# Final down-projection pair and closing RMS norm reworked to run in two token halves

A Trainium2 kernel in raw Bass, reviewed for correctness before it was run.

## The reference

~~~python
import math
import jax, jax.numpy as jnp
from jax import lax
import numpy as np
D_MODEL = 2048
BATCH = 1
SEQ = 512
DEPTH = 1
GRID_W = 64
HEAD_DIM = 128
MIX_WIDTH = D_MODEL
NA_WIDTH = MIX_WIDTH // 2
DA_WIDTH = MIX_WIDTH - NA_WIDTH
NA_HEADS = NA_WIDTH // HEAD_DIM
DA_HEADS = DA_WIDTH // HEAD_DIM
DA_QK_DIM = HEAD_DIM // 2
NA_WIN_ROWS_MAX = 8
NA_WIN_COLS = 16
T5_BUCKETS = 32
T5_MAX_DIST = 128
D_FF = -(-8 * D_MODEL // (3 * 256)) * 256
Q_BLOCK = 128
EPS = 1e-6
PROJ_WIDTH = 3 * NA_WIDTH + 2 * DA_HEADS * 2 * DA_QK_DIM + DA_WIDTH
kernel_name = "hybrid_na_diffattn_adaln_block"
def rms_norm(x, g):
    xf = x.astype(jnp.float32)
    y = xf * lax.rsqrt(jnp.mean(xf * xf, axis=-1, keepdims=True) + EPS)
    return (y * g.astype(jnp.float32)).astype(x.dtype)
def neighbourhood_attention(q, k, v, rpb):
    B, S, H, dh = q.shape
    rows = S // GRID_W
    kr = min(NA_WIN_ROWS_MAX, rows)
    kc = NA_WIN_COLS
    qg = q.reshape(B, rows, GRID_W, H, dh)
    kg = k.reshape(B, rows, GRID_W, H, dh)
    vg = v.reshape(B, rows, GRID_W, H, dh)
    r = jnp.arange(rows)
    row_start = jnp.clip(r - kr // 2, 0, rows - kr)
    key_rows = row_start[:, None] + jnp.arange(kr)[None, :]
    k_band = kg[:, key_rows]
    v_band = vg[:, key_rows]
    cidx = jnp.arange(GRID_W)
    col_start = jnp.clip(cidx - kc // 2, 0, GRID_W - kc)
    in_win = (cidx[None, :] >= col_start[:, None]) & (cidx[None, :] < col_start[:, None] + kc)
    rel_r = key_rows - r[:, None] + NA_WIN_ROWS_MAX - 1
    rel_c = jnp.clip(cidx[None, :] - cidx[:, None], -(kc - 1), kc - 1) + NA_WIN_COLS - 1
    bias = rpb.astype(jnp.float32)[:, rel_r[:, None, :, None], rel_c[None, :, None, :]]
    s = jnp.einsum('brqhd,brjkhd->bhrqjk', qg, k_band).astype(jnp.float32) * (dh ** -0.5)
    s = s + bias[None]
    s = jnp.where(in_win[:, None, :], s, -jnp.inf)
    p = jax.nn.softmax(s.reshape(B, H, rows, GRID_W, kr * GRID_W), axis=-1)
    p = p.reshape(B, H, rows, GRID_W, kr, GRID_W).astype(v.dtype)
    o = jnp.einsum('bhrqjk,brjkhd->brqhd', p, v_band)
    return o.reshape(B, S, H * dh)
def t5_bucket(rel):
    nb = T5_BUCKETS // 2
    ret = jnp.where(rel > 0, nb, 0)
    n = jnp.abs(rel)
    max_exact = nb // 2
    nf = jnp.maximum(n, 1).astype(jnp.float32)
    large = max_exact + (jnp.log(nf / max_exact) / math.log(T5_MAX_DIST / max_exact)
                         * (nb - max_exact)).astype(jnp.int32)
    large = jnp.minimum(large, nb - 1)
    return ret + jnp.where(n < max_exact, n, large)
def differential_attention(q, k, v, t5_table, lam):
    B, S, H, _, dq = q.shape
    nblk = S // Q_BLOCK
    kpos = jnp.arange(S)
    q_blocks = jnp.moveaxis(q.reshape(B, nblk, Q_BLOCK, H, 2, dq), 1, 0)
    starts = jnp.arange(nblk) * Q_BLOCK
    table = t5_table.astype(jnp.float32)
    scale = dq ** -0.5
    def block_fn(args):
        qb, start = args
        qpos = start + jnp.arange(Q_BLOCK)
        bias = jnp.transpose(table[t5_bucket(kpos[None, :] - qpos[:, None])], (2, 0, 1))
        s = jnp.einsum('bqhmd,bkhmd->bhmqk', qb, k).astype(jnp.float32) * scale
        s = s + bias[None, :, None]
        p = jax.nn.softmax(s, axis=-1)
        a = (p[:, :, 0] - lam * p[:, :, 1]).astype(v.dtype)
        return jnp.einsum('bhqk,bkhd->bqhd', a, v)
    o = lax.map(block_fn, (q_blocks, starts))
    return jnp.moveaxis(o, 0, 1).reshape(B, S, H, v.shape[-1])
def setup_inputs(seed: int = 0) -> dict:
    key = jax.random.key(seed)
    ks = jax.random.split(key, 20)
    f32 = jnp.float32
    D = D_MODEL
    nrm = lambda k, shape, s: jax.random.normal(k, shape, f32) * s
    return {
        "x": nrm(ks[0], (BATCH, SEQ, D), 1.0),
        "c": nrm(ks[1], (BATCH, D), 1.0),
        "w_ada": nrm(ks[2], (DEPTH, D, 6 * D), 0.5 * D ** -0.5),
        "b_ada": nrm(ks[3], (DEPTH, 6 * D), 0.01),
        "norm1_g": 1.0 + nrm(ks[4], (DEPTH, D), 0.02),
        "w_in": nrm(ks[5], (DEPTH, D, PROJ_WIDTH), D ** -0.5),
        "na_rpb": nrm(ks[6], (DEPTH, NA_HEADS, 2 * NA_WIN_ROWS_MAX - 1, 2 * NA_WIN_COLS - 1), 0.5),
        "na_out_g": 1.0 + nrm(ks[7], (DEPTH, NA_WIDTH), 0.02),
        "da_lambda": nrm(ks[8], (DEPTH, 4, DA_QK_DIM), 0.1),
        "da_subln_g": 1.0 + nrm(ks[9], (DEPTH, HEAD_DIM), 0.02),
        "t5_table": nrm(ks[10], (T5_BUCKETS, DA_HEADS), 0.5),
        "w_out": nrm(ks[11], (DEPTH, MIX_WIDTH, D), MIX_WIDTH ** -0.5),
        "norm2_g": 1.0 + nrm(ks[12], (DEPTH, D), 0.02),
        "w_gate": nrm(ks[13], (DEPTH, D, D_FF), D ** -0.5),
        "w_up": nrm(ks[14], (DEPTH, D, D_FF), D ** -0.5),
        "w_down": nrm(ks[15], (DEPTH, D_FF, D), D_FF ** -0.5),
        "final_g": 1.0 + nrm(ks[16], (D,), 0.02),
    }
def reference(x, c, w_ada, b_ada, norm1_g, w_in, na_rpb, na_out_g, da_lambda, da_subln_g,
              t5_table, w_out, norm2_g, w_gate, w_up, w_down, final_g):
    B, S, D = x.shape
    cs = jax.nn.silu(c)
    o1 = NA_WIDTH
    o2 = o1 + NA_WIDTH
    o3 = o2 + NA_WIDTH
    o4 = o3 + DA_HEADS * 2 * DA_QK_DIM
    o5 = o4 + DA_HEADS * 2 * DA_QK_DIM
    for layer in range(DEPTH):
        mod = cs @ w_ada[layer] + b_ada[layer]
        sh1, sc1, g1, sh2, sc2, g2 = jnp.split(mod, 6, axis=-1)
        h = rms_norm(x, norm1_g[layer]) * (1 + sc1[:, None]) + sh1[:, None]
        proj = h @ w_in[layer]
        na_q = proj[..., :o1].reshape(B, S, NA_HEADS, HEAD_DIM)
        na_k = proj[..., o1:o2].reshape(B, S, NA_HEADS, HEAD_DIM)
        na_v = proj[..., o2:o3].reshape(B, S, NA_HEADS, HEAD_DIM)
        da_q = proj[..., o3:o4].reshape(B, S, DA_HEADS, 2, DA_QK_DIM)
        da_k = proj[..., o4:o5].reshape(B, S, DA_HEADS, 2, DA_QK_DIM)
        da_v = proj[..., o5:].reshape(B, S, DA_HEADS, HEAD_DIM)
        na_o = rms_norm(neighbourhood_attention(na_q, na_k, na_v, na_rpb[layer]), na_out_g[layer])
        lam_init = 0.8 - 0.6 * math.exp(-0.3 * layer)
        lp = da_lambda[layer].astype(jnp.float32)
        lam = jnp.exp(jnp.sum(lp[0] * lp[1])) - jnp.exp(jnp.sum(lp[2] * lp[3])) + lam_init
        da_o = differential_attention(da_q, da_k, da_v, t5_table, lam)
        da_o = (rms_norm(da_o, da_subln_g[layer]) * (1.0 - lam_init)).reshape(B, S, DA_WIDTH)
        mix = jnp.concatenate([na_o, da_o], axis=-1) @ w_out[layer]
        x = x + g1[:, None] * mix
        h2 = rms_norm(x, norm2_g[layer]) * (1 + sc2[:, None]) + sh2[:, None]
        ff = (jax.nn.silu(h2 @ w_gate[layer]) * (h2 @ w_up[layer])) @ w_down[layer]
        x = x + g2[:, None] * ff
    return rms_norm(x, final_g)
_drawn_inputs = setup_inputs
def setup_inputs(seed=0):
    import zlib
    import numpy as np
    out = dict(_drawn_inputs(seed))
    spreads = {}
    factors = {'b_ada': 3.978,
     'norm1_g': 8.0,
     'na_out_g': 8.0,
     'da_lambda': 5.745,
     'da_subln_g': 8.0,
     't5_table': 2.825,
     'norm2_g': 8.0,
     'final_g': 2.906}
    for name, (base, spread) in spreads.items():
        noise = np.random.default_rng([zlib.crc32(name.encode()), seed]).standard_normal(out[name].shape)
        drawn = base * np.exp(spread * noise) if base else spread * noise
        out[name] = __import__('jax').numpy.asarray(drawn.astype(out[name].dtype))
    for name, factor in factors.items():
        out[name] = (out[name] * factor).astype(out[name].dtype)
    return out
~~~

## The kernel before

This version passed the check below.

Parts that the change does not touch are left out, as marked.

~~~python
import math
from contextlib import ExitStack
import numpy as np
import concourse.bass as bass
from concourse import mybir
from concourse.alu_op_type import AluOpType as ALU
F32 = mybir.dt.float32
F32R = mybir.dt.float32r
ACT = mybir.ActivationFunctionType
AX = mybir.AxisListType
P = 128
D = 2048
S = 512
KT = D // P
QB = S // P
NH = 16
NAH = 8
GW = 64
WIN = 16
RR, RC = 15, 31
GR = S // GW
TC = GW // QB
SUB = 8
SW = SUB * GR
NSUB = GW // SUB
NA_FROM = (5, 3, 1, 0)
NA_WIDTH = (3, 4, 4, 3)
NA_SKIP = (0, 0, 0, SW)
FF = 5632
FT = FF // P
CH = 4
FC = FT // CH
HALF = KT // 2
PW = HALF * P
PH = 7
HS = S // 2
NPL = 4
FS = FT - NPL
NF = 7
PLAIN0 = (0, FT - 2 * PH)
ST0 = 2 * PH
UPDATES = 3
EPS = 1e-6
LAM_INIT = 0.8 - 0.6 * math.exp(-0.3 * 0)
BIG = 1e30
LAG = 1
BW = 2 * (NAH - 1) * GW
RAW_A, RAW_B = 6, 4
FIRST = 2
KA, KB = 8, 6
ROWS = (2, 1, 1, 2, 1, 1, 2, 1, 1, 2, 1, 1)
NK = KA + KB
# ... lines 53 to 55 left out
AO = 8
ADA = {"na4": (6, -6), "da4": (4, 48 - 4 * (NAH + 1)), "da6": (4, 48 - 4 * (NAH + 1))}
ADA_O = 72
MIX_POOL = 12
# ... lines 60 to 62 left out
SHIFT = 4 * HALF
SD0 = DOWN0 + SHIFT
PD2 = SD0 + NF * HALF
PCOLS = PH * P
ORDER = ((0, 0), (0, 1), (1, 0), (1, 1))
BY_HALF = ((1, 0), (1, 1), (0, 0), (0, 1))
BY_TILE = ((0, 0), (1, 0), (0, 1), (1, 1))
RAW_OF = {(0, 0): 0, (0, 1): 2, (1, 0): 3, (1, 1): 1}
GRP0 = NH + KT // 2
PAD = 64
SPLIT_NO = {"A11": 0, "A22": 2, "S3": 3, "S2": 4, "S1": 5, "A12": 6, "S4": 8}
FORM_SLOT = {"A11": 0, "A22": 1, "S2": 0, "S3": 3, "S1": 4, "A12": 1, "S4": 3}
FIRST_SLOT = {"A11": 0, "A22": 4, "A12": 3, "S3": 1, "S2": 0, "S1": 4, "S4": 4}
FIRST_NO = {"A22": -1, "A12": 0, "A11": 3, "S3": 4, "S2": 5, "S1": 6, "S4": 8}
FORM_RAW = {"A11": 0, "A22": 3, "S2": 3, "S3": 0, "S1": 2, "A12": 1, "S4": 1}
# ... lines 78 to 82 left out
def layer(nc, x, c, w_ada, b_ada, norm1_g, w_first, w_in, rpb, na_g, lam_p, sub_g, t5, w_out, norm2_g, w_gu, w_down,
          final_g, out):
    ctx = ExitStack()
    with ctx:
        def sb(name, cols, dt=F32, parts=P):
            return ctx.enter_context(nc.sbuf_tensor(name, [parts, cols], dt))
        def sem(name):
            return ctx.enter_context(nc.semaphore(name))
        def bank(name):
            return ctx.enter_context(nc.psum_tensor(name, [P, S], F32))
        h_at = (nc.sbuf_base + 31) // 32 * 32
        H = sb("H", 2 * KT * S, F32R)
        H_hi, H_lo = H[:, 0:KT * S], H[:, KT * S:2 * KT * S]
        x_at = (nc.sbuf_base + 31) // 32 * 32
        X = sb("X", KT * S)
# ... lines 98 to 122 left out
        LINE = 128
# ... lines 124 to 130 left out
        TW = HALF * HS
# ... lines 132 to 149 left out
        PT = [[split_att[:, S * (2 * i + w):S * (2 * i + w + 1)] for w in range(2)] for i in range(2)]
# ... lines 151 to 163 left out
        rpb_d = nc.dram_tensor("rpb_d", [2 * PAD + NAH * RR * RC], F32, kind="Internal")
        t5_d = nc.dram_tensor("t5_d", [NAH, 1024], F32, kind="Internal")
        f_d = nc.dram_tensor("f_d", [FT, P, S], F32, kind="Internal")
        keys_d = nc.dram_tensor("keys_d", [NK, P, S], F32, kind="Internal")
        PS = ctx.enter_context(nc.psum_tensor("PS", [P, 2 * S], F32))
# ... lines 169 to 210 left out
        pool_sq, sq_added = sem("pool_sq"), sem("sq_added")
        na_scaled = sem("na_scaled")
        mix_hi, mix_ready, mix_ready_p = sem("mix_hi"), sem("mix_ready"), sem("mix_ready_p")
        x_new = sem("x_new")
        t_made, h2_hi = sem("t_made"), sem("h2_hi")
        mlp_ready = sem("mlp_ready")
        gated, f_made, f_hi = sem("gated"), sem("f_made"), sem("f_hi")
        t_step, t_hi, t_lo = sem("t_step"), sem("t_hi"), sem("t_lo")
        summed, p1_kept, b_kept, u_made = sem("summed"), sem("p1_kept"), sem("b_kept"), sem("u_made")
        c11_made, c12_made, c2_made, silu_made = sem("c11_made"), sem("c12_made"), sem("c2_made"), sem("silu_made")
        f_stored, f_ready = sem("f_stored"), sem("f_ready")
        early_in, f_in = [sem(f"early_in{i}") for i in range(2)], [sem(f"f_in{i}") for i in range(7)]
        e_in = [sem(f"e_in{i}") for i in range(2)]
        dve_passed, pool_passed = sem("dve_passed"), sem("pool_passed")
        y_made, y_out = sem("y_made"), sem("y_out")
        def blocks(ap):
            return ap.rearrange("p (q t) -> p q t", t=P)
        def w_parts(slot):
            if slot < 2:
                return W_hi[:, slot * PW:slot * PW + PW], W_lo[:, slot * PW:slot * PW + PW]
            return W2_hi[:, :], W2_lo[:, :]
        def form_parts(slot):
            if slot < 2:
                hi, lo = w_parts(slot)
                return hi.rearrange("p (k c) -> p k c", c=HS), lo.rearrange("p (k c) -> p k c", c=HS)
            c0 = (slot - 3) * 4 * S
            return [h[:, c0:c0 + 4 * S].rearrange("p (k c) -> p k c", c=S)[:, :, HS:S] for h in (H_hi, H_lo)]
        def raw_part(slot):
            return raw[:, slot * PW:slot * PW + PW]
        def raw_form(slot):
            return raw_part(slot).rearrange("p (k c) -> p k c", c=HS)
# ... lines 242 to 249 left out
        LAND = {"T2": T2, "T3": T3, "T4": T4, "H": (H_hi, H_lo, H_f), "T1": T1}
        IN_H = (("H", 4), ("H", 5), ("H", 6), ("H", 7))
        EARLY = (("T4", 0), ("T4", 1), ("T4", 2), ("T4", 3), ("T2", 0), ("T2", 1), ("T2", 2), ("T2", 3)) + IN_H\
            + (("T3", 0), ("T3", 1))
        LATE = tuple(("H", k) for k in (8, 9, 10, 11, 12, 13, 14, 0, 4, 5, 6, 7, 1, 2))
        LAST = (("T2", 0), ("T2", 1), ("T2", 2), ("T2", 3), ("T3", 0), ("T3", 1), ("T3", 2), ("T3", 3)) + IN_H\
            + (("T1", 0), ("T1", 1))
        HOMES = {"early": EARLY, "late": LATE, "last": LAST}
        ENDING = [(i, h, b) for h in (1, 0) for i in (HALF - 2, HALF - 1) for b in range(2)]
        def ending_no(n):
            return SD0 - 7 + n + 2 * (n >= 6)
        MOVED = tuple(j for j in range(2 * PH) if EARLY[j] != LATE[j])
        def f_home(where, j):
            name, k = where[j]
            return [a[:, k * S:k * S + S] for a in LAND[name]]
        RUNS = [("early", 0, 4), ("early", 4, 8), ("early", 8, 12), ("early", 12, 14),
# ... lines 266 to 271 left out
        def load_f(eng, r, n_used):
            kind, j0, j1 = RUNS[r]
            n = j1 - j0
            t0 = {"early": 0, "late": 0, "b1": ST0, "b2": ST0 + HALF, "last": PLAIN0[1]}[kind] + j0
            eng.wait_ge(used, n_used)
            eng.wait_ge(f_stored, 16 * (t0 + n))
            src = f_d.ap()[t0:t0 + n].rearrange("t p n -> p t n")
# ... lines 279 to 292 left out
        def b2_part(j):
            return [a[:, (HALF + j) * S:(HALF + j + 2) * S] for a in (H_hi, H_lo, H_f)]
        def down_no(c, i, q):
            return 4 * i + ((DOWN0, PD2)[c] + q)
        def plain_landed(slot, c, i):
            h = slot % 2
            k0, k2 = (1, 2)[h], (2, 1)[h]
            base = landings(slot, FT - 1 + GRP0)
            return 16 * k0 * i + (base + 16 * k0) if c == 0 else\
                 16 * k2 * i + (base + 16 * (k0 * HALF + HALF + k2))
        def form_landed(slot, f, shift):
            if not shift:
                return landings(slot, f + GRP0)
            return 16 * f + (landings(slot, FT - 1 + GRP0) + 16 * ((1, 2)[slot % 2] * HALF + 1 - FT))
        T_DONE = 6 * HALF
        def stage(u):
            e = (tail, gf)[u % 2]
            return e[:, 0:2 * S]
        def landings(slot, group):
            return 16 * group + 16 * (4, 4, 4, 4, 1 - NK, 1 - NK)[slot]
        SUM_PE = (5, 7, 9, 11, 13, 15)
        SUM_DVE = tuple(k for k in range(KT) if k not in SUM_PE)
        KEY_SLOTS = (0, 1, 4, 5)
        LATE_SLOTS = (2, 3, 0, 1)
        C_AFTER = (2, 3, 5, 9)
        def piece_no(p, w, each):
            return 4 * p + (HEAD0 + w) if each == 4 else 6 * p + w
        def pieces_of(p):
            return 4 if p < NK else 6
        PAIR1 = [(b, k) for k in range(HALF) for b in range(2)]
        PAIR2 = [(0, k) for k in range(HALF, HALF + LAG)]
# ... lines 324 to 326 left out
        PAIR_SRC = (0, 2, 1, 3)
        PAIR_MIX = [(0, 0), (0, 1), (1, 0), (1, 1)] + PAIR1[4:]
        def wait_before(eng, passed, what, value):
            eng.wait_ge(what, value)
            if not isinstance(value, int):
                eng.sem_inc(passed, 1)
        def backwards(ap):
            return blocks(ap)[:, :, ::-1]
        def q_tiles(ap, natural):
            if natural:
                return ap.rearrange("p (r c) -> p c r", r=GR)[:, ::-1, ::-1]
            return ap.rearrange("p (c r) -> p c r", r=GR)
        def key_subs(ap, natural):
            if natural:
                return ap.rearrange("p (r s c) -> p s r c", r=GR, s=NSUB)
# ... lines 342 to 361 left out
        def _(sp):
            def load(slot, src, cols):
                sp.dma_start(raw[:, slot * PW:slot * PW + cols], src).then_inc(raw_in[slot], 16)
            def load_head(p, w, each):
                piece = w + 2 * (each == 4 and w >= 2)
                if isinstance(p, int) and p < FIRST:
                    half, c0 = piece % 2, (3 * p + piece // 2) * P
                    sp.dma_start(blocks(raw[:, w * PW:w * PW + PW]),
                                 w_first[HALF * half:HALF * half + HALF, :, c0:c0 + P].rearrange("k p c -> p k c"))\
                        .then_inc(raw_in[w], 16)
                    return
                load(w, w_in[bass.ds(6 * p + (piece - 6 * FIRST), 1)].rearrange("a p n -> (a p) n"), PW)
            def load_key(p):
                sp.dma_start(key_land, keys_d.ap()[bass.ds(p, 1)].rearrange("a p n -> (a p) n")).then_inc(key_in, 16)
            def load_ada(half, u):
                sp.dma_start(adar[:, half * 1024:half * 1024 + 1024],
                             w_ada[bass.ds(64 + u, 1)].rearrange("a p n -> (a p) n")).then_inc(ada_in[half], 16)
            def load_mod(i):
                if i >= 4:
# ... lines 381 to 506 left out
            def load_tiles(slot, i, m0, t0, n):
                done = 0
                while done < n:
                    ch, k = divmod(t0 + done, FC)
                    some = min(n - done, FC - k)
                    sp.dma_start(raw[:, slot * PW + done * P:slot * PW + (done + some) * P],
                                 w_down[bass.ds((i + i if t0 == 0 else 2 * i) + (m0 + ch * KT), 1)].rearrange("a p n -> (a p) n")[:, k * P:(k + some) * P])\
                        .then_inc(raw_in[slot], 16)
                    done += some
            def load_plain(c, i, h, b):
# ... lines 517 to 529 left out
            for q in range(4):
                sp.wait_ge(lo_done, down_no(0, 0, q) + 1)
                load_plain(0, 1, *ORDER[q])
            with sp.Fori(2, HALF - 1) as i:
                for q in range(4):
                    sp.wait_ge(lo_done, down_no(0, i, q - 3))
                    load_plain(0, i, *BY_HALF[q])
            for n, (i, h, b) in enumerate(ENDING):
# ... lines 538 to 561 left out
            sp.wait_ge(lo_done, split_no(FT + HALF - 1, "S3", SHIFT))
            load_plain(1, 0, 0, 0)
            sp.wait_ge(lo_done, split_no(FT + HALF - 1, "S1", SHIFT))
            load_plain(1, 0, 0, 1)
            sp.wait_ge(summed, 4 * (FS + HALF))
            load_plain(1, 0, 1, 0)
            sp.wait_ge(lo_done, split_no(FT + HALF - 1, "S4", SHIFT))
            load_plain(1, 0, 1, 1)
            with sp.Fori(1, HALF - 1) as i:
                for q in range(4):
                    sp.wait_ge(lo_done, down_no(1, i, q - 3))
                    load_plain(1, i, *ORDER[q])
            for q in (0, 2, 1, 3):
                sp.wait_ge(lo_done, down_no(1, HALF - 2, 2 if q == 1 else q) + 1)
                load_plain(1, HALF - 1, *ORDER[q])
            for g in range(KT // 2):
                sp.wait_ge(y_made, 2 * g + 2)
                sp.dma_start(out[:, 2 * g * S:2 * (g + 1) * S], X[:, 2 * g * S:2 * (g + 1) * S]).then_inc(y_out, 16)
            sp.wait_ge(y_out, 16 * KT // 2)
        @block.tensor
        def _(pe):
            def tile(bank, w, j, src_hi, src_lo, k, start, stop):
                wh, wl = w[0][:, j * P:j * P + P], w[1][:, j * P:j * P + P]
                xh, xl = src_hi[:, k * S:k * S + S], src_lo[:, k * S:k * S + S]
                pe.matmul(bank[:, :], wh, xh, start=start, stop=False)
                pe.matmul(bank[:, :], wh, xl, start=False, stop=False)
                return pe.matmul(bank[:, :], wl, xh, start=False, stop=stop)
            def piece(n, slot, bank, src_hi, src_lo, kts, last_k, between=()):
                pe.wait_ge(lo_done, n + 1)
                for j, k in enumerate(kts):
                    if j in between:
                        between[j]()
                    mm = tile(bank, w_parts(slot), j, src_hi, src_lo, k, k == 0, k == last_k)
                mm.then_inc(used, 1)
            def pair(n, banks, ready, between1=(), between2=(), order1=PAIR1):
                for order, slots, n1, between in ((order1, (0, 2), n, between1), (PAIR2, (1, 2), n + 2, between2)):
                    seen = set()
                    for i, (b, k) in enumerate(order):
# ... lines 600 to 607 left out
                        if k % HALF == HALF - 1:
                            mm.then_inc(used, 1)
            def half_kts(h):
                return range(HALF * h, HALF * h + HALF)
            def scores(a, kind, q):
# ... lines 613 to 625 left out
                pe.matmul(out, qh[:, cols], kl[:, keys], start=False, stop=False)
                pe.matmul(out, ql[:, cols], kh[:, keys], start=False, stop=True).then_inc(scored, 1)
            def da_scores(a, t0, q):
                qh, ql, kh, kl = q_hi, q_lo, k_hi, k_lo
# ... lines 630 to 636 left out
                for m in range(2):
# ... lines 638 to 640 left out
                    pe.matmul(out, qh[r, cols], kl[r, :], start=False, stop=False)
                    pe.matmul(out, ql[r, cols], kh[r, :], start=False, stop=True).then_inc(scored, 1)
            def turn_v(a, kind):
                pe.wait_ge(v_out, a + 1)
# ... lines 645 to 869 left out
            with pe.Fori(NPL + 1, FT) as f:
                product_set(f)
            def down_pair(c, i, banks, banks_free, where, order=ORDER, f_wait=None):
                for q, (h, b) in enumerate(order):
                    opens, closes = (h, b) not in order[2:], (h, b) in order[2:]
                    if order == BY_TILE:
                        opens, closes = h == 0, h == 1
                    if opens:
                        banks_free(b)
                    pe.wait_ge(lo_done, down_no(c, i, q) + 1)
                    wh, wl = w_parts(q % 2)
                    for j in range(PH):
                        if f_wait and b == 0:
                            pe.wait_ge(f_ready, ready_no(f_wait, PH * h + j))
                        hi, lo = wh[:, j * P:j * P + P], wl[:, j * P:j * P + P]
                        xh, xl, _ = f_home(where, PH * h + j)
                        pe.matmul(banks[b][:, :], hi, xh, start=opens and j == 0, stop=False)
                        pe.matmul(banks[b][:, :], hi, xl, start=False, stop=False)
                        mm = pe.matmul(banks[b][:, :], lo, xh, start=False, stop=closes and j == PH - 1)
                    mm.then_inc(used, 1)
            OM = (Ob, Mb)
            def added(i, count):
                return lambda b: pe.wait_ge(x_new, 2 * i + (count - 3 + b))
            down_pair(0, 0, OM, lambda b: pe.wait_ge(u_made, 4 * FS - 3), EARLY, f_wait="early")
            down_pair(0, 1, Tb, lambda b: pe.wait_ge(u_made, 4 * FS - 3), EARLY, BY_HALF)
            pe.wait_ge(f_ready, 2 * PH + len(MOVED))
            with pe.Fori(1, HALF // 2 - 1) as j:
                down_pair(0, 2 * j, OM, added(2 * j, KT), LATE, BY_HALF)
                down_pair(0, 2 * j + 1, Tb, added(2 * j + 1, KT), LATE, BY_HALF)
            for n, (i, h, b) in enumerate(ENDING):
# ... lines 900 to 903 left out
                for j in range(PH):
# ... lines 905 to 908 left out
                    mm = pe.matmul(bank[:, :], lo, xh, start=False, stop=h == 0 and j == PH - 1, skip_group_check=True)
                mm.then_inc(used, 1)
            def down_set(f, first=False):
                pe.wait_ge(c11_made, nth(f) - 1)
# ... lines 913 to 920 left out
                if first:
                    pe.wait_ge(x_new, 2 * KT - 1)
                form(f, "S2", Tb[0], T2c, shift=SHIFT, first=first)
                pe.wait_ge(u_made, 4 * f - 4 * NPL)
                form(f, "S3", Sb[1], T3c, shift=SHIFT, first=first)
                pe.wait_ge(c12_made, 2 * f - 2 * NPL)
                form(f, "S1", Sb[0], T1c, reopen=True, shift=SHIFT, first=first)
                pe.wait_ge(p1_kept, nth(f))
                form(f, "A12", Pb[0], B21, start=False, reopen=True, low_first=True, shift=SHIFT, first=first,
                     ready=ready_no("b2", 6) if first else None)
                pe.wait_ge(c2_made, 2 * f - (2 * NPL - 2))
                form(f, "S4", Sb[0], B22, start=False, reopen=True, shift=SHIFT, first=first)
            down_set(FT, True)
            with pe.Fori(FT + 1, FT + HALF) as f:
                down_set(f)
            down_pair(1, 0, OM, lambda b: pe.wait_ge(x_new, 2 * KT + 2 * HALF - 2), LAST, f_wait="last")
            down_pair(1, 1, Tb, lambda b: pe.wait_ge(x_new, 3 * KT), LAST)
            with pe.Fori(1, HALF // 2 - 1) as j:
                down_pair(1, 2 * j, OM, added(2 * j, 3 * KT), LAST)
                down_pair(1, 2 * j + 1, Tb, added(2 * j + 1, 3 * KT), LAST)
            down_pair(1, HALF - 2, OM, added(HALF - 2, 3 * KT), LAST)
            down_pair(1, HALF - 1, Tb, added(HALF - 1, 3 * KT), LAST, BY_TILE)
            token_sum(2)
        @block.scalar
        def _(act):
            def split(n, slot, raw_slot, count, cols=PW, slot_free=2):
                act.wait_ge(raw_in[raw_slot], count)
                if slot_free:
                    act.wait_ge(used, n + (1 - slot_free))
                act.activation(w_parts(slot)[0][:, 0:cols], raw[:, raw_slot * PW:raw_slot * PW + cols],
                               ACT.Copy).then_inc(hi_done, 1)
            def split_head(p, w, each):
                split(piece_no(p, w, each), w % 2, w, landings(w, p))
            def exp(a, kind, q):
                maps = 1 if kind == "na" else 2
                for m in range(maps):
                    t = q * maps + m
                    act.wait_ge(biased, score_no(a, kind) + (t + 1))
                    e = na_scores(q) if kind == "na" else E0[q] if m == 0 else E1[q % 2]
                    act.activation(e, e, ACT.Exp, bias=nmax[:, t:t + 1], scale=-1.0, accum_out=rs[:, t:t + 1])\
                        .then_inc(exped, 1)
            def take_out(p, w, each, views, what, scale):
                act.wait_ge(used, piece_no(p, w, each) + 1)
                act.activation(*views, ACT.Copy, scale=scale).then_inc(what, 1)
            def take_q(p, each, kind):
                take_out(p, 1, each, q_views(kind, q_hi, Pb[0][:, :]), q_high, -q_scale(kind))
            def take_v4(p, kind):
                if kind == "na":
                    last = NSUB - 1
                    dst, src = key_subs(vT, False), key_subs(Pb[1][:, :], True)
                    act.wait_ge(used, piece_no(p, 3, 4) + 1)
                    act.activation(dst[:, 0], src[:, last], ACT.Copy).then_inc(v_part, 1)
                    take_out(p, 3, 4, (dst[:, 1:NSUB], src[:, 0:last]), v_out, 1.0)
                else:
                    take_out(p, 3, 4, (vT, Pb[1][:, :]), v_out, 1.0)
            def take_turned_na(a, g):
                act.wait_ge(turned, 4 * a + 2 * g + 2)
                if not isinstance(a, int) or a > 0:
                    act.wait_ge(weighed, 4 * a)
                act.activation(PN_hi[:, g * S:g * S + S], Tb[g][:, :], ACT.Copy).then_inc(t_high, 2)
            def take_turned(a, k):
                act.wait_ge(turned, 4 * a + (k + 1))
                if k >= 2 or not isinstance(a, int) or a > 0:
                    act.wait_ge(weighed, 4 * a + (k - 1))
                act.activation(PT[k % 2][0], Tb[k % 2][:, :], ACT.Copy).then_inc(t_high, 1)
            def take_v_high(a):
                act.wait_ge(v_turned, a + 1)
                act.activation(V_hi, Mb[:, :], ACT.Copy).then_inc(v_high, 1)
            def o_square(a):
                act.wait_ge(weighed, 4 * a + 4)
                act.activation(sq[:, 0:S], Ob[:, :], ACT.Square).then_inc(o_sq, 1)
            def inverse_root(width, log_sem, n, done):
                act.activation(root[:, :], Mb[:, :], ACT.Ln, bias=eps[:, 0:1], scale=1.0 / width).then_inc(log_sem, 1)
                act.wait_ge(log_sem, n)
                act.activation(rstd[:, :], root[:, :], ACT.Exp, scale=-0.5).then_inc(done, 1)
            def o_rooted(a):
                act.wait_ge(o_sum, a - (NAH - 1))
                inverse_root(P, o_log, a - (NAH - 1), o_rstd)
            def all_root(n, width):
                act.wait_ge(stat_made, n - 1) if n > 1 else act.wait_ge(sq_summed, len(SUM_PE) + 1)
                inverse_root(width, log_made, n, root_made)
            def token_root(n):
                act.wait_ge(x_new, KT if n == 3 else KT * (UPDATES + 1))
                act.activation(sq[:, 0:S], X[:, (KT - 1) * S:], ACT.Square).then_inc(last_sq, 1)
                if n == 3:
                    split_out(KT // 2, 2, 1, 3)
                act.wait_ge(stat_made, n - 1)
                inverse_root(D, log_made, n, root_made)
            def take_key(p):
                act.wait_ge(key_in, 16 * p + 16)
                act.activation(k_hi, key_land, ACT.Copy).then_inc(k_high, 1)
            def na_step4(p, pkind, a):
                split_head(p, 1, 4)
# ... lines 1014 to 1291 left out
            def t_high_down(u):
                for i, t in enumerate((T1, T3, T2, T4)):
                    act.wait_ge(t_step, T_DONE + 4 * u + 1 + i)
                    act.activation(t[0][:, u * HS:u * HS + HS], t[2][:, u * HS:u * HS + HS], ACT.Copy).then_inc(t_hi, 1)
            def split_ending(n):
                i, h, b = ENDING[n]
# ... lines 1298 to 1332 left out
            def keep_p1_down(f):
                act.wait_ge(used, form_no(f, 1, SHIFT))
                act.wait_ge(c12_made, 2 * f - 2 * NPL)
                act.activation(p1s, Pb[0][:, 0:S], ACT.Copy).then_inc(p1_kept, 1)
            def down_set(f, last=False):
                split_form(f, "S3", summed, 4 * f + (1 - 4 * NPL), form_no(f, 0, SHIFT))
# ... lines 1339 to 1357 left out
                split_loaded(f + 1, "A11", SD0 + 3, SHIFT)
                b2_high(6)
                split_form(f, "S4", summed, 4 * f + (4 - 4 * NPL), SD0 + 5, FIRST_SLOT)
                split_loaded(f + 1, "A22", SD0 + 4, SHIFT)
            first_set(FT)
            with act.Fori(FT + 1, FT + HALF - 1) as f:
                down_set(f)
            down_set(FT + HALF - 1, last=True)
            f_high("last", 0, 1, 2, 3)
            split_down(1, 0, 1, slot_free=3)
            f_high("last", 4, 5, 6, 7)
            split_down(1, 0, 2)
            f_high("last", 8, 9, 10, 11, 12, 13)
            split_down(1, 0, 3)
            split_down(1, 1, 0)
            with act.Fori(1, HALF - 1) as i:
                for q in range(1, 4):
                    split_down(1, i, q)
                split_down(1, i + 1, 0)
            for q in range(1, 4):
                split_down(1, HALF - 1, q, BY_TILE)
            act.activation(root_warm[:, :], eps[:, :], ACT.Ln)
            token_root(4)
        @block.vector
        def _(dve):
            def split(n, slot, raw_slot, cols=PW):
                dve.wait_ge(hi_done, n + 1)
                hi, lo = w_parts(slot)
                dve.tensor_tensor(lo[:, 0:cols], raw[:, raw_slot * PW:raw_slot * PW + cols], hi[:, 0:cols].bitcast(F32),
                                  ALU.subtract).then_inc(lo_done, 1)
            def split_head(p, w, each):
                split(piece_no(p, w, each), w % 2, w)
            def dot(wt, acc, count_sem):
                half = acc % 2
                dve.tensor_tensor_reduce(wt, wt, csb[:, half * 1024:half * 1024 + 1024], 1.0, 0.0, ALU.mult, ALU.add,
                                         st[:, acc:acc + 1]).then_inc(count_sem, 1)
            def ada(p, form, v):
                u, _ = ada_of(p, form)
# ... lines 1396 to 1423 left out
            def normalise(a, kind, q):
                t0 = score_no(a, kind)
                if kind == "na":
# ... lines 1427 to 1430 left out
                    e = na_scores(q)
                    dve.tensor_scalar(e, e, rr[:, q:q + 1], None, ALU.mult).then_inc(probs, 1)
                    return
                dve.wait_ge(exped, t0 + (2 * q + 2))
# ... lines 1435 to 1446 left out
            def take_v(a):
                dve.wait_ge(v_high, a + 1)
                dve.tensor_tensor(V_lo, Mb[:, :], V_hi.bitcast(F32), ALU.subtract).then_inc(v_ready, 1)
            def turned_low(a, k):
                dve.wait_ge(t_high, 4 * a + (k + 1))
                hi, lo = PT[k % 2]
                dve.tensor_tensor(lo, Tb[k % 2][:, :], hi.bitcast(F32), ALU.subtract).then_inc(turned_out, 1)
            def turned_low_na(a, g):
                dve.wait_ge(t_high, 4 * a + 2 * g + 2)
                at = slice(g * S, g * S + S)
                dve.tensor_tensor(PN_lo[:, at], Tb[g][:, :], PN_hi[:, at].bitcast(F32), ALU.subtract).then_inc(turned_out, 2)
            def q_low(a, bank, kind):
                dve.wait_ge(q_high, a + 1)
                if kind == "na":
                    lo, q, hi = q_tiles(q_lo[:, :], False), q_tiles(bank[:, :], True), q_tiles(q_hi.bitcast(F32), False)
                else:
                    lo, q, hi = blocks(q_lo[:, :]), backwards(bank[:, :]), blocks(q_hi.bitcast(F32))
                dve.scalar_tensor_tensor(lo, q, -q_scale(kind), hi, ALU.mult, ALU.subtract).then_inc(q_out, 1)
            def k_low(a, src):
                dve.wait_ge(k_high, a + 1)
# ... lines 1467 to 2154 left out
            split_down(1, 0, 3)
            def rest(i, banks):
                split_down(1, i + 1, 0)
                for b in range(2):
                    update_x(2 * i + b, banks[b], 5 * KT, down_no(1, i, 2 + b) + 1)
            def plain_pair(i, banks):
                for q in range(1, 4):
                    split_down(1, i, q)
                rest(i, banks)
            rest(0, (Ob, Mb))
            plain_pair(1, Tb)
            with dve.Fori(1, HALF // 2 - 1) as j:
                plain_pair(2 * j, (Ob, Mb))
                plain_pair(2 * j + 1, Tb)
            plain_pair(HALF - 2, (Ob, Mb))
            split_down(1, HALF - 1, 1, BY_TILE)
            split_down(1, HALF - 1, 2, BY_TILE)
            add_down(1, HALF - 1, 0, BY_TILE)
            split_down(1, HALF - 1, 3, BY_TILE)
            add_down(1, HALF - 1, 1, BY_TILE)
            token_rstd(4)
            for k in range(KT):
                xk = X[:, k * S:k * S + S]
                dve.scalar_tensor_tensor(xk, xk, gfin[:, k:k + 1], rstd[:, :], ALU.mult, ALU.mult).then_inc(y_made, 1)
        @block.gpsimd
        def _(pool):
            small = raw[0:NAH, 2 * PW:3 * PW]
            rpb_rows = raw[0:NAH, 3 * PW:3 * PW + RR * RC]
            t5_cols = raw[0:NAH, 3 * PW + S:3 * PW + S + 32]
            zeros = raw[0:1, 3 * PW + S + 32:3 * PW + S + 32 + PAD]
            pool.dma_start(rpb_rows, rpb).then_inc(tab_in, 16)
            pool.dma_start(t5_cols, t5).then_inc(tab_in, 16)
            pool.memset(small[0:NAH, :], 0.0).then_inc(tab_ready, 1)
            pool.memset(zeros, 0.0).then_inc(tab_ready, 1)
            pool.memset(ident[:, :], 0.0).then_inc(id_ready, 1)
            pool.memset(sqacc[:, :], 0.0).then_inc(acc_zero, 1)
            pool.wait_ge(tab_in, 32)
            pool.tensor_scalar(rpb_rows, rpb_rows, -1.0, None, ALU.mult).then_inc(tab_ready, 1)
            pool.tensor_scalar(t5_cols, t5_cols, -1.0, None, ALU.mult).then_inc(tab_ready, 1)
            pool.wait_ge(tab_ready, 4)
            starts = bucket_starts()
            for t in range(16):
                lo, hi = starts[t], starts[t + 1]
                behind = small[0:NAH, S - hi:S - lo]
                pool.tensor_scalar(behind, behind, t5_cols[:, t:t + 1], None, ALU.add).then_inc(tab_ready, 1)
                if t:
                    ahead = small[0:NAH, S - 1 + lo:S - 1 + hi]
                    pool.tensor_scalar(ahead, ahead, t5_cols[:, 16 + t:17 + t], None, ALU.add).then_inc(tab_ready, 1)
            pool.wait_ge(tab_ready, 35)
            pool.dma_start(t5_d.ap(), small[0:NAH, 0:1024]).then_inc(tab_out, 16)
            flat = rpb_d.ap()
            pool.dma_start(flat[PAD:PAD + NAH * RR * RC].rearrange("(h n) -> h n", h=NAH), rpb_rows).then_inc(tab_out, 16)
# ... lines 2207 to 2230 left out
            def da_bias(a):
                src = bass.AP(t5_d, 0, [[1024, NAH], [1, P], [1, BW]])
                pool.dma_start(bias, src[bass.ds(a - NAH, 1)].rearrange("a p u -> (a p) u")).then_inc(bias_in, 16)
            def add_square(k, n):
                xk = X[:, bass.ds(k * S, S)]
                pool.tensor_tensor(sq[:, S:2 * S], xk, xk, ALU.mult).then_inc(pool_sq, 1)
                pool.wait_ge(pool_sq, n + 1)
                pool.tensor_tensor(sqacc[:, :], sqacc[:, :], sq[:, S:2 * S], ALU.add).then_inc(sq_added, 1)
                pool.wait_ge(sq_added, n + 1)
            pool.wait_ge(id_ready, 2)
            pool.wait_ge(acc_zero, 1)
            for e in range(NK):
                pool.wait_ge(key_out, e + 1)
                pool.dma_start(keys_d.ap()[e], key_stage[e % 4]).then_inc(key_stored[e % 4], 16)
            na_bias_mask(0)
            with pool.Fori(1, NAH) as a:
# ... lines 2247 to 2256 left out
            pool.wait_ge(stat_made, 1)
            pool.memset(sqacc[:, :], 0.0).then_inc(acc_zero, 1)
            for k in range(MIX_POOL):
                pool.wait_ge(mix_hi, k + 1)
                pool.tensor_tensor(H_lo[:, k * S:k * S + S], X[:, k * S:k * S + S], H_hi[:, k * S:k * S + S].bitcast(F32),
                                   ALU.subtract).then_inc(mix_ready_p, 1)
            for g in range(4):
                pool.wait_ge(mix_ready_p, 4 * g + 4) if g < MIX_POOL // 4 else \
# ... lines 2265 to 2267 left out
            with pool.Fori(0, KT - 1) as m:
                pool.wait_ge(x_new, m + 1)
                add_square(m, m + NAH)
            def store_f(f):
                pool.wait_ge(f_made, f + 1)
                pool.dma_start(f_d.ap()[bass.ds(f, 1)].rearrange("a p n -> (a p) n"), ftile).then_inc(f_stored, 16)
            def load_stage(u):
                if u >= 2:
# ... lines 2276 to 2284 left out
            store_f(FT - 1)
            load_f(pool, 7, DOWN0)
            pool.wait_ge(x_new, KT + 1)
            pool.wait_ge(f_stored, 16 * FT)
            for u in range(HALF):
                load_stage(u)
            for r in (8, 9):
                load_f(pool, r, SD0 - 4)
            for r in range(10, 14):
                load_f(pool, r, SD0)
            for r, n in enumerate((PD2 - 4, PD2 - 3, PD2 - 2, PD2 - 2)):
                load_f(pool, 14 + r, n)
            pool.wait_ge(x_new, 3 * KT + 1)
            pool.memset(sqacc[:, :], 0.0).then_inc(acc_zero, 1)
            pool.wait_ge(acc_zero, 3)
            with pool.Fori(0, KT - 1) as m:
                pool.wait_ge(x_new, m + (UPDATES * KT + 1))
                add_square(m, m + (NAH + KT - 1))
def kernel(x, c, w_ada, b_ada, norm1_g, w_in, na_rpb, na_out_g, da_lambda, da_subln_g, t5_table, w_out, norm2_g,
           w_gate, w_up, w_down, final_g):
    import concourse.bacc as bacc
    from concourse.bass_utils import run_bass_kernel_spmd
    def columns(v):
        return np.asarray(v).reshape(-1, P).T
    def pieces(w, blocks):
        return np.asarray(w).reshape(2, HALF, P, blocks, P).transpose(3, 0, 2, 1, 4).reshape(2 * blocks, P, PW)
    wi = np.asarray(w_in[0]).reshape(D, 2, 3, NAH, P).transpose(0, 1, 3, 2, 4).reshape(D, 3 * D)
    n_first = 3 * FIRST * P
    gu = np.stack([pieces(w_gate[0], FT).reshape(FT, 2, P, PW), pieces(w_up[0], FT).reshape(FT, 2, P, PW)], axis=1)
    arrays = {
        "x": np.asarray(x)[0].T.reshape(KT, P, S).transpose(1, 0, 2).reshape(P, KT * S),
# ... lines 2316 to 2333 left out
    for name, a in arrays.items():
        a = np.ascontiguousarray(a)
        ins["in_" + name] = a
        args.append(nc.dram_tensor("in_" + name, a.shape, mybir.dt.from_np(a.dtype), kind="ExternalInput").ap())
    args.append(nc.dram_tensor("out_0", (P, KT * S), F32, kind="ExternalOutput").ap())
# ... lines 2339 to 2343 left out
~~~

## The change

The last pair of output tiles is computed in two token halves, so the closing RMS norm of the first 256 tokens can run while TensorE still works on the second 256. All four weight pieces of that pair stay resident, two in the usual weight slots and two in free tiles of H. ScalarE multiplies the 14 finished tiles by `gfin` ahead of time, so VectorE then needs only a few broadcast multiplies by `rstd`. Output leaves in seven batched DMAs instead of eight.

~~~diff
--- before.py
+++ after.py
@@ -222,8 +222,10 @@
         early_in, f_in = [sem(f"early_in{i}") for i in range(2)], [sem(f"f_in{i}") for i in range(7)]
         e_in = [sem(f"e_in{i}") for i in range(2)]
         dve_passed, pool_passed = sem("dve_passed"), sem("pool_passed")
         y_made, y_out = sem("y_made"), sem("y_out")
+        half_new, half_sq, half_added = sem("half_new"), sem("half_sq"), sem("half_added")
+        half_sum, half_log, half_root, gained = sem("half_sum"), sem("half_log"), sem("half_root"), sem("gained")
         def blocks(ap):
             return ap.rearrange("p (q t) -> p q t", t=P)
         def w_parts(slot):
             if slot < 2:
@@ -304,8 +306,21 @@
             if not shift:
                 return landings(slot, f + GRP0)
             return 16 * f + (landings(slot, FT - 1 + GRP0) + 16 * ((1, 2)[slot % 2] * HALF + 1 - FT))
         T_DONE = 6 * HALF
+        DONE = KT - 2
+        BATCHES = (((0, 7), (7, DONE), (DONE, KT)), ((DONE, KT), (0, 5), (5, 10), (10, DONE)))
+        def last_parts(q):
+            if q < 2:
+                return w_parts(q)
+            c0 = (HALF + 2 * (q - 2)) * S
+            return [h[:, c0:c0 + PW] for h in (H_hi, H_lo)]
+        def token_half(k, h, n=1):
+            return X[:, k * S:(k + n) * S].rearrange("p (t n) -> p t n", n=S)[:, :, h * HS:h * HS + HS]
+        def half_cols(ap, h):
+            return ap[:, h * HS:h * HS + HS]
+        half_squares = [[half_cols(sq[:, 0:S], b) for b in range(2)], [gate_a, gate_b]]
+        half_banks = (Pb[0], Sb[1])
         def stage(u):
             e = (tail, gf)[u % 2]
             return e[:, 0:2 * S]
         def landings(slot, group):
@@ -573,12 +588,17 @@
                     load_plain(1, i, *ORDER[q])
             for q in (0, 2, 1, 3):
                 sp.wait_ge(lo_done, down_no(1, HALF - 2, 2 if q == 1 else q) + 1)
                 load_plain(1, HALF - 1, *ORDER[q])
-            for g in range(KT // 2):
-                sp.wait_ge(y_made, 2 * g + 2)
-                sp.dma_start(out[:, 2 * g * S:2 * (g + 1) * S], X[:, 2 * g * S:2 * (g + 1) * S]).then_inc(y_out, 16)
-            sp.wait_ge(y_out, 16 * KT // 2)
+            n_made = n_out = 0
+            for h in range(2):
+                for k0, k1 in BATCHES[h]:
+                    n_made += 2 if k0 == DONE else 1
+                    n_out += 1
+                    sp.wait_ge(y_made, n_made)
+                    to = out[:, k0 * S:k1 * S].rearrange("p (t n) -> p t n", n=S)[:, :, h * HS:h * HS + HS]
+                    sp.dma_start(to, token_half(k0, h, k1 - k0)).then_inc(y_out, 16)
+            sp.wait_ge(y_out, 16 * n_out)
         @block.tensor
         def _(pe):
             def tile(bank, w, j, src_hi, src_lo, k, start, stop):
                 wh, wl = w[0][:, j * P:j * P + P], w[1][:, j * P:j * P + P]
@@ -938,10 +958,38 @@
             with pe.Fori(1, HALF // 2 - 1) as j:
                 down_pair(1, 2 * j, OM, added(2 * j, 3 * KT), LAST)
                 down_pair(1, 2 * j + 1, Tb, added(2 * j + 1, 3 * KT), LAST)
             down_pair(1, HALF - 2, OM, added(HALF - 2, 3 * KT), LAST)
-            down_pair(1, HALF - 1, Tb, added(HALF - 1, 3 * KT), LAST, BY_TILE)
-            token_sum(2)
+            def sum_first_half():
+                pe.wait_ge(half_added, 2)
+                pe.matmul(half_cols(half_banks[0], 0), ones[:, :], half_cols(sqacc, 0), start=True, stop=True)\
+                    .then_inc(half_sum, 1)
+            for h in range(2):
+                for b in range(2):
+                    if h == 0:
+                        pe.wait_ge(x_new, 3 * KT + 2 * (HALF - 2) + b - 1)
+                    out_half = half_cols((Tb, (Ob, Mb))[h][b], h)
+                    for kh in range(2):
+                        q = 2 * b + kh
+                        if h == 0:
+                            pe.wait_ge(lo_done, down_no(1, HALF - 1, q) + 1)
+                        elif b == 0:
+                            pe.wait_ge(x_new, 3 * KT + DONE)
+                        wh, wl = last_parts(q)
+                        for j in range(PH):
+                            if (h, b, kh, j) == (1, 0, 1, 0):
+                                sum_first_half()
+                            hi, lo = wh[:, j * P:j * P + P], wl[:, j * P:j * P + P]
+                            xh, xl = [half_cols(x, h) for x in f_home(LAST, PH * kh + j)[0:2]]
+                            pe.matmul(out_half, hi, xh, start=kh == 0 and j == 0, stop=False)
+                            pe.matmul(out_half, hi, xl, start=False, stop=False)
+                            mm = pe.matmul(out_half, lo, xh, start=False, stop=kh == 1 and j == PH - 1)
+                    mm.then_inc(used, 1)
+            pe.wait_ge(half_added, 3)
+            pe.matmul(half_cols(half_banks[1], 1), ones[:, :], half_cols(sqacc, 1), start=True, stop=False)
+            pe.wait_ge(half_sq, 4)
+            pe.matmul(half_cols(half_banks[1], 1), ones[:, :], half_squares[1][1], start=False, stop=True)\
+                .then_inc(half_sum, 1)
         @block.scalar
         def _(act):
             def split(n, slot, raw_slot, count, cols=PW, slot_free=2):
                 act.wait_ge(raw_in[raw_slot], count)
@@ -1369,16 +1417,41 @@
             split_down(1, 0, 2)
             f_high("last", 8, 9, 10, 11, 12, 13)
             split_down(1, 0, 3)
             split_down(1, 1, 0)
-            with act.Fori(1, HALF - 1) as i:
+            act.preload_act_table_set("natural_log_exp_and_others")
+            def with_gain(k):
+                act.wait_ge(sq_added, k + (NAH + KT))
+                xk = X[:, bass.ds(k * S, S)]
+                act.activation(xk, xk, ACT.Copy, scale=gfin[:, bass.ds(k, 1)]).then_inc(gained, 1)
+            def split_last(q):
+                slot = RAW_OF[BY_TILE[q]]
+                act.wait_ge(raw_in[slot], plain_landed(slot, 1, HALF - 1))
+                act.wait_ge(used, down_no(1, HALF - 2, 3 if q == 1 else 2))
+                act.activation(last_parts(q)[0][:, 0:PCOLS], raw[:, slot * PW:slot * PW + PCOLS], ACT.Copy)\
+                    .then_inc(hi_done, 1)
+            for q in range(1, 4):
+                split_down(1, 1, q)
+            split_down(1, 2, 0)
+            with act.Fori(2, HALF - 1) as i:
                 for q in range(1, 4):
                     split_down(1, i, q)
+                with_gain(2 * i - 4)
+                with_gain(2 * i - 3)
                 split_down(1, i + 1, 0)
             for q in range(1, 4):
-                split_down(1, HALF - 1, q, BY_TILE)
-            act.activation(root_warm[:, :], eps[:, :], ACT.Ln)
-            token_root(4)
+                split_last(q)
+            for k in range(2 * HALF - 6, DONE):
+                with_gain(k)
+            for h in range(2):
+                for b in range(2):
+                    act.wait_ge(half_new, 2 * h + b + 1)
+                    act.activation(half_squares[h][b], token_half(DONE + b, h)[:, 0], ACT.Square).then_inc(half_sq, 1)
+                act.wait_ge(half_sum, h + 1)
+                act.activation(half_cols(root, h), half_cols(half_banks[h], h), ACT.Ln, bias=eps[:, 0:1], scale=1.0 / D)\
+                    .then_inc(half_log, 1)
+                act.wait_ge(half_log, h + 1)
+                act.activation(half_cols(rstd, h), half_cols(root, h), ACT.Exp, scale=-0.5).then_inc(half_root, 1)
         @block.vector
         def _(dve):
             def split(n, slot, raw_slot, cols=PW):
                 dve.wait_ge(hi_done, n + 1)
@@ -2166,17 +2239,54 @@
             with dve.Fori(1, HALF // 2 - 1) as j:
                 plain_pair(2 * j, (Ob, Mb))
                 plain_pair(2 * j + 1, Tb)
             plain_pair(HALF - 2, (Ob, Mb))
-            split_down(1, HALF - 1, 1, BY_TILE)
-            split_down(1, HALF - 1, 2, BY_TILE)
-            add_down(1, HALF - 1, 0, BY_TILE)
-            split_down(1, HALF - 1, 3, BY_TILE)
-            add_down(1, HALF - 1, 1, BY_TILE)
-            token_rstd(4)
-            for k in range(KT):
-                xk = X[:, k * S:k * S + S]
-                dve.scalar_tensor_tensor(xk, xk, gfin[:, k:k + 1], rstd[:, :], ALU.mult, ALU.mult).then_inc(y_made, 1)
+            def split_last(q):
+                dve.wait_ge(hi_done, down_no(1, HALF - 1, q) + 1)
+                hi, lo = last_parts(q)
+                slot = RAW_OF[BY_TILE[q]]
+                dve.tensor_tensor(lo[:, 0:PCOLS], raw[:, slot * PW:slot * PW + PCOLS], hi[:, 0:PCOLS].bitcast(F32),
+                                  ALU.subtract).then_inc(lo_done, 1)
+            def update_half(h, b):
+                dve.wait_ge(used, down_no(1, HALF - 1, 2 * h + b) + 1)
+                xh = token_half(DONE + b, h)[:, 0]
+                dve.scalar_tensor_tensor(xh, half_cols((Tb, (Ob, Mb))[h][b], h), mod[:, 5 * KT + DONE + b:5 * KT + DONE + b + 1],
+                                         xh, ALU.mult, ALU.add).then_inc(half_new, 1)
+            def add_half(h, b):
+                dve.wait_ge(half_sq, 2 * h + b + 1)
+                if h + b:
+                    dve.wait_ge(half_added, 2 * h + b)
+                else:
+                    dve.wait_ge(sq_added, NAH + KT - 1 + DONE)
+                acc = half_cols(sqacc, h)
+                dve.tensor_tensor(acc, acc, half_squares[h][b], ALU.add).then_inc(half_added, 1)
+            def scale_batch(h, k0, k1):
+                xs = token_half(k0, h, k1 - k0)
+                dve.tensor_tensor(xs, xs, half_cols(rstd, h).unsqueeze(1).broadcast_to([P, k1 - k0, HS]), ALU.mult)\
+                    .then_inc(y_made, 1)
+            def scale_last(h):
+                for b in range(2):
+                    xh = token_half(DONE + b, h)[:, 0]
+                    dve.scalar_tensor_tensor(xh, xh, gfin[:, DONE + b:DONE + b + 1], half_cols(rstd, h), ALU.mult, ALU.mult)\
+                        .then_inc(y_made, 1)
+            for q in range(1, 4):
+                split_last(q)
+            update_half(0, 0)
+            update_half(0, 1)
+            add_half(0, 0)
+            add_half(0, 1)
+            dve.wait_ge(half_root, 1)
+            dve.wait_ge(gained, DONE)
+            scale_batch(0, *BATCHES[0][0])
+            update_half(1, 0)
+            scale_batch(0, *BATCHES[0][1])
+            add_half(1, 0)
+            scale_last(0)
+            update_half(1, 1)
+            dve.wait_ge(half_root, 2)
+            scale_last(1)
+            for k0, k1 in BATCHES[1][1:]:
+                scale_batch(1, k0, k1)
         @block.gpsimd
         def _(pool):
             small = raw[0:NAH, 2 * PW:3 * PW]
             rpb_rows = raw[0:NAH, 3 * PW:3 * PW + RR * RC]
@@ -2296,9 +2406,9 @@
                 load_f(pool, 14 + r, n)
             pool.wait_ge(x_new, 3 * KT + 1)
             pool.memset(sqacc[:, :], 0.0).then_inc(acc_zero, 1)
             pool.wait_ge(acc_zero, 3)
-            with pool.Fori(0, KT - 1) as m:
+            with pool.Fori(0, DONE) as m:
                 pool.wait_ge(x_new, m + (UPDATES * KT + 1))
                 add_square(m, m + (NAH + KT - 1))
 def kernel(x, c, w_ada, b_ada, norm1_g, w_in, na_rpb, na_out_g, da_lambda, da_subln_g, t5_table, w_out, norm2_g,
            w_gate, w_up, w_down, final_g):
~~~

## The check

The check is the build for the chip, then a run in the instruction-level simulator with its race detector on. The run must end, and the outputs must be finite and agree with the reference within bounds. The ways it can end:

A. it passes
B. a data race: two accesses to the same memory (SBUF, PSUM or DRAM) that nothing orders, a PSUM bank conflict among them
C. a semaphore race: a wait that different increments can meet, or an increment or clear that is not ordered with a wait and can change what the wait sees
D. deadlock or hang: instructions wait on each other for ever, whether the build finds the cycle, the simulator stops, or the run times out
E. NaN or inf turns up in an output or on the way
F. wrong values: finite, but they differ from the reference by more than the check allows
G. a read of memory that was never written or still holds another tile's data, or an access out of bounds
H. the build refuses the kernel: no space, an operand or instruction that the hardware rules do not allow, or a check of the builder such as low-precision accumulation
I. the chip stops the program with an error

## The review, before the run

**Least trusted: the reuse of weight slot 1 in ScalarE's `split_last`.** The numbering is that `used >= n+1` means piece n has been multiplied.
- `update_x(..., down_no(1, i, 2 + b) + 1)` follows this.
- `split` follows it too: with `slot_free=2` it waits for `used >= n - 1`, so piece n-2 is done.
- The T2 load at `PD2 - 4` and `split_down(1, 0, 1, slot_free=3)` fit the same rule.

For q=1, `last_parts(1)` is `w_parts(1)`. The last reader of that slot is piece (1, 6, 3), because `down_pair(1, HALF - 2, ...)` takes `w_parts(q % 2)`. Its number is PD2+27, so the slot is free at `used >= PD2+28`. The old `split_down(1, 7, 1)` waited for n-1 = PD2+28. The new line is `act.wait_ge(used, down_no(1, HALF - 2, 3 if q == 1 else 2))`, which gives PD2+27. That says only that piece (1, 6, 2) is done.

Nothing else on ScalarE closes the gap:
- The preceding `split_down(1, 7, 0)` also waits for PD2+27, so the new wait adds nothing.
- `with_gain(8)` and `with_gain(9)` depend on pair 4.
- Raw slot 3 is loaded after `lo_done` of piece (1, 6, 2), which does not involve TensorE finishing (1, 6, 3).
- VectorE's `split_last(1)` follows `update_x` of tile 13, so the W_lo write is ordered. The W_hi write by ScalarE comes earlier and is not.

In time, the q=0 split of 896 columns takes about 0.9 µs. Piece (1, 6, 3) is 21 matmuls of 512 columns, several microseconds. ScalarE therefore overwrites `W_hi[:, PW:PW+896]` while TensorE still reads it.

**Weights for q=2 and q=3.** They go to H tiles 8–9 and 10–11. LAST uses only H 4–7, and the b2 operands there were finished with the last form. Safe.

**`used`.** TensorE increments once per (h, b), four in total. `update_half` waits for `down_no(1, 7, 2h+b)+1`. Matches.

**PSUM.**
- Half 0 writes Tb after `x_new` 59+b, when tiles 10 and 11 have been read.
- Half 1 writes Ob/Mb after 62, when tiles 12 and 13 have been read.
- VectorE reads each bank only after its group ends.
- The sums use Pb[0] and Sb[1], idle since the forms. Safe.

**Statistics.**
- Pool now adds 14 tiles, n = 23..36, so `sq_added` ends at 37 = `NAH + KT - 1 + DONE`.
- `with_gain(k)` waits for k+24, after square k.
- `gained` reaches 10 in the loop (i = 2..6) plus 4 after it, which is 14.
- `half_added` reaches 3 and `half_sq` reaches 4, as TensorE expects.

**Deadlock.** `sum_first_half` needs only half-0 updates, squares and adds, none of which waits on half 1. `with_gain(2i-3)` needs pair i-2, whose splits are already issued. No cycle.

**X and output.** `y_made` goes 1, 2, 4, 6, 7, 8, 9 in the order SP waits. Halves use disjoint columns, and tiles 14 and 15 are squared before `scale_last`.

**Numerics.** Multiplying by `gfin` after the square and by `rstd` later gives the same product as before.

**Not visible.** The width and dtype of `gate_a`/`gate_b`, `preload_act_table_set`, and the `unsqueeze(1).broadcast_to` view cannot be confirmed from the text shown. A mismatch there would stop the build.

Chances: A 4%, B 84%, C 1%, D 2%, E 1%, F 3%, G 1%, H 4%, I 0%.

Forecast: B

## The result

The version failed with a data race.

~~~text
RaceCondition: Single-core race (core 0)
WRITE(W_hi) without proper synchronization with prior op READ(W_hi) which is PE instruction #10840, but this WRITE is only synchronized with PE instructions through #10838.
Prior Instruction I-5485 :  PE Matmult out=[dt.float32@M_set:[[512, 128], [1, 512]]] in=[dt.float32r@T3_55_set+3584:[[4096, 128], [1, 512]], dt.float32r@W_hi_set+1024:[[2048, 128], [1, 128]]] start_tensor_calc=False stop_tensor_calc=False tile_size=(128, 128) tile_position=(0, 0) 
Current Instruction I-7347 : ACT Activation wait:S[used]>=539 out=[dt.float32r@W_hi_set+1024:[[2048, 128], [1, 896]]] in=[dt.float32@raw_set+3072:[[6144, 128], [1, 896]], 0, 1, 0] func=ActivationFunctionType.Copy  update:S[hi_done]++1
~~~

## The repair

A later version passed the same check. Against the failing version:

~~~diff
--- before.py
+++ after.py
@@ -1420,19 +1420,19 @@
             split_down(1, 1, 0)
             act.preload_act_table_set("natural_log_exp_and_others")
             def with_gain(k):
                 act.wait_ge(sq_added, k + (NAH + KT))
                 xk = X[:, bass.ds(k * S, S)]
                 act.activation(xk, xk, ACT.Copy, scale=gfin[:, bass.ds(k, 1)]).then_inc(gained, 1)
             def split_last(q):
                 slot = RAW_OF[BY_TILE[q]]
                 act.wait_ge(raw_in[slot], plain_landed(slot, 1, HALF - 1))
-                act.wait_ge(used, down_no(1, HALF - 2, 3 if q == 1 else 2))
+                act.wait_ge(used, down_no(1, HALF - 2, 3 if q == 1 else 2) + 1)
                 act.activation(last_parts(q)[0][:, 0:PCOLS], raw[:, slot * PW:slot * PW + PCOLS], ACT.Copy)\
                     .then_inc(hi_done, 1)
             for q in range(1, 4):
                 split_down(1, 1, q)
             split_down(1, 2, 0)
             with act.Fori(2, HALF - 1) as i:
                 for q in range(1, 4):
                     split_down(1, i, q)
                 with_gain(2 * i - 4)
~~~

## Why

**The faulty line.** ScalarE's new `split_last` guards its write with `act.wait_ge(used, down_no(1, HALF - 2, 3 if q == 1 else 2))`. For q=1 the destination lies in `last_parts(1)`, which is `w_parts(1)`, columns 1024 to 2047 of `W_hi`. The last earlier reader of that slot is the fourth piece of `down_pair(1, HALF - 2, OM, ...)`, because that function takes `w_parts(q % 2)`.

**The convention.** A piece's last matmul carries `mm.then_inc(used, 1)`, and piece n is finished when `used >= n + 1`. VectorE's `rest` relies on this with `down_no(1, i, 2 + b) + 1`, and `update_half` has the same `+ 1` in `down_no(1, HALF - 1, 2 * h + b) + 1`, where TensorE increments `used` once per (h, b). The new line waits for the number of the piece it must outlast, without the `+ 1`.

**The arithmetic.** `down_no(1, 6, 3)` is 4·6 + PD2 + 3 = PD2 + 27. The message shows `wait:S[used]>=539`, so PD2 is 512 and piece (1, 6, 3) has number 539. `used >= 539` proves that piece 538, which is (1, 6, 2), is done. Piece 539 needs 540.

**The message matches this write and this read.**
- The write reads `raw_set+3072`, which is raw slot 3, and fills `W_hi_set+1024` with 896 columns. `RAW_OF[BY_TILE[1]]` is `RAW_OF[(1, 0)]` = 3, `PW` is 1024 and `PCOLS` is 896. Under `ORDER` the piece (1, 0) is q=2 and goes to W slot 0, so within the second half this is q=1 of `split_last`.
- The read uses the first weight tile of slot 1, writes M with `start_tensor_calc=False`, and takes its moving operand from T3. Piece (1, 6, 3) has h=1, b=1: bank `Mb`, not opening, and its first moving tile is `LAST[7]` = `("T3", 3)`.
- The write is "only synchronized with PE instructions through #10838" and the read is #10840. That fits a wait which ends with piece 538, just before piece 539's matmuls.

**Why nothing else orders them.** `split_down(1, i + 1, 0)` in the last loop trip (i=6) precedes this write. By the printed `split` rule it waits for n − 1 = 539 as well, although the body of `split_down` is left out. The raw load behind `raw_in` is gated on `lo_done` of piece (1, 6, 2), which says nothing of TensorE finishing piece (1, 6, 3). The gains in that trip depend on older tiles.

By the same `split` rule the removed `split_down(1, HALF - 1, q, BY_TILE)` waited for 540 at q=1. The rewrite lost one count.

**The repair.** It is one line, the same wait with `+ 1`. At q=1 it becomes `used >= 540`, met only after the last matmul of piece 539. This cures the fault: the write now truly comes after every earlier read of the slot. The later version passed the whole check.

For q=2 and q=3 the wait rises from 538 to 539. That has no effect, since ScalarE has already passed 540 at q=1 and those pieces go to H tiles 8 to 11.

**W_lo.** VectorE's `split_last(1)` waits for `hi_done`, so it follows the repaired write. In the failing version it already came after `update_x` of tile 13, which is passed `down_no(1, 6, 3) + 1`. The repair changes nothing there, and the message names only `W_hi`.

**Not settled.** No values were compared in the failing run, so whether the overlap would have changed them there is not shown.

## On a chip

Yes, it could do harm: ScalarE and TensorE run independently, and the Trainium skill ("Trainium Architecture — The Big Picture") calls unsynchronised access to the same memory a real hazard. By the code, piece (1, 6, 3) could multiply with weights meant for tile 14, giving wrong finite values in tile 13 and, through the token sums, in every output of the affected tokens. How often the two overlap on a chip is not shown.

## The review in hindsight

The review named the right line and the right letter. The deciding step was to find the slot's last reader first, "its number is PD2+27, so the slot is free at `used >= PD2+28`", and only then to read the new wait, which gives PD2+27. It then closed each other path that could have ordered the write: the previous split, the gains, the raw load and VectorE's later update.

One sentence claims more than was worked out. "ScalarE therefore overwrites" follows a timing estimate that leaves out how long the raw load takes to land. The missing order alone was enough for the forecast, and that part was sound. The value given for `split_down(1, 7, 0)` rests on the printed `split`, since the body of `split_down` is left out.

## What to carry to other kernels

When a helper with a built-in wait offset is replaced by a hand-written wait, work out the old threshold as a number and compare it with the new one. With a completion counter that is raised once per piece, in order, with pieces numbered from 0, "piece n is done" is `n + 1`; a wait on n covers the pieces through n − 1 and not piece n. For each buffer that is used again, find its last reader on every engine and check that the wait covers that reader, not its neighbour in the other slot.
